# Two gated-mixer layers with MLPs and normalisations over a 256-token sequence

A Trainium2 kernel in Tile, and a series of changes to it. Each change is traced through the code, then its result is given.

The kernel streams weight matrices in chunks of four 128-row tiles through three `raw` buffers, splits each half chunk into a high and a low part on ACT and V, and multiplies the parts on PE into `acc` banks. `run()` walks the halves in order and calls `tick()` after each one until the last four; `tick()` advances generators such as `g_rs1`, `g_glow` and `g_head`, which emit the work on norms, gates and finished accumulators between the matmuls. At most one ready generator advances per tick when fewer than five are active and at most two otherwise, the first ready ones in the list; a new generator's first advance comes on top of these. Under `tc.manual_schedule()` each engine receives its instructions in the order in which they are emitted. Tiles share slots by tag: 26 for `s`, six each for `t1` and `t2`, and two PSUM banks for `tp`.

## The inputs

The reference program's inputs, by name, type and shape:

~~~text
x: float32 [1, 256, 2048]
gla_norm: float32 [1, 2048]
gla_w_in: float32 [1, 2048, 6160]
gla_w_gate_up: float32 [1, 16, 1024]
gla_b_gate: float32 [1, 1024]
gla_o_norm: float32 [1, 512]
gla_w_out: float32 [1, 2048, 2048]
s5_norm: float32 [0, 2048]
s5_w_in: float32 [0, 2048, 1024]
s5_lam_re: float32 [0, 64, 64]
s5_lam_im: float32 [0, 64, 64]
s5_log_dt: float32 [0, 64]
s5_b_re: float32 [0, 64, 64, 16]
s5_b_im: float32 [0, 64, 64, 16]
s5_c_re: float32 [0, 64, 16, 64]
s5_c_im: float32 [0, 64, 16, 64]
s5_d: float32 [0, 1024]
s5_w_out: float32 [0, 1024, 4096]
mlp_norm: float32 [1, 2048]
mlp_w_up: float32 [1, 2048, 8192]
mlp_w_down: float32 [1, 8192, 2048]
final_norm: float32 [2048]
norm_mix_g_2: float32 [1, 2048]
w_in_2: float32 [1, 2048, 14336]
gate_b_2: float32 [1, 6144]
rel_table_2: float32 [32, 8]
w_attn_o_2: float32 [1, 1024, 2048]
lru_conv_w_2: float32 [1, 4, 1024]
lru_conv_b_2: float32 [1, 1024]
lru_wa_2: float32 [1, 8, 128, 128]
lru_ba_2: float32 [1, 1024]
lru_wx_2: float32 [1, 8, 128, 128]
lru_bx_2: float32 [1, 1024]
lru_lambda_2: float32 [1, 1024]
w_lru_o_2: float32 [1, 1024, 2048]
sc_conv_w_2: float32 [1, 3, 1024]
w_sc_o_2: float32 [1, 1024, 2048]
w_out_2: float32 [1, 2048, 2048]
norm_mlp_g_2: float32 [1, 2048]
w_mlp_up_2: float32 [1, 2048, 8192]
w_mlp_down_2: float32 [1, 8192, 2048]
final_g_2: float32 [2048]
~~~

## The kernel

This version passes the check below. Parts that the changes do not touch are left out, as marked.

~~~python
import math
from contextlib import ExitStack
import numpy as np
import concourse.bass as bass
from concourse import mybir
from concourse.masks import make_identity
F32 = mybir.dt.float32
F32R = mybir.dt.float32r
AF = mybir.ActivationFunctionType
ALU = mybir.AluOpType
AX = mybir.AxisListType
D = 2048
S = 256
KB = 512
EPS = 1e-6
LOOK = 3
RAW = 3
BUDGET = 1
WARM = 8
NSLOT = 26
class Job:
    def __init__(self, w, kts, act, ev, key, need=None, pre=None, swap=False):
        self.w, self.kts, self.act, self.ev, self.key, self.swap = w, kts, act, ev, key, swap
        self.need = need or (lambda kt: ())
        self.pre = pre
def two_blocks(tc, A, out):
    nc = tc.nc
    es = ExitStack()
    with es:
        cp = es.enter_context(tc.tile_pool(name="cp", bufs=1))
        rawp = es.enter_context(tc.tile_pool(name="rawp", bufs=RAW))
        whp = es.enter_context(tc.tile_pool(name="whp", bufs=LOOK + 1))
        slp = es.enter_context(tc.tile_pool(name="slp", bufs=NSLOT))
        t2p = es.enter_context(tc.tile_pool(name="t2p", bufs=6))
        t1p = es.enter_context(tc.tile_pool(name="t1p", bufs=6))
        smp = es.enter_context(tc.tile_pool(name="smp", bufs=24))
        ps = es.enter_context(tc.tile_pool(name="ps", bufs=2, space=bass.MemoryType.PSUM))
        dr = es.enter_context(tc.tile_pool(name="dr", bufs=1, space=bass.MemoryType.DRAM))
        es.enter_context(tc.manual_schedule())
        V, ACT, PE, POOL = nc.vector, nc.scalar, nc.tensor, nc.gpsimd
        def slot(shape, dt=F32, name="s"):
            return slp.tile(shape, dt, name=name, tag="s")
        def t2(name="t2", shape=(128, 512)):
            return t2p.tile(list(shape), F32, name=name, tag="t2")
        def t1(name="t1"):
            return t1p.tile([128, 256], F32, name=name, tag="t1")
        def sm(n, name="sm"):
            return smp.tile([128, n], F32, name=name, tag="sm")
        def tpt(shape, name="tp"):
            return ps.tile(shape, F32, name=name, tag="tp", bufs=2)
        def flat(ap):
            return ap.rearrange("p a b -> p (a b)")
        active, gens = [], {}
        def start(key, gen):
            rec = [gen, None, False]
            gens[key] = rec
            active.append(rec)
            return rec
        def advance(rec):
            try:
                rec[1] = next(rec[0]) or 0
            except StopIteration:
                rec[2] = True
                active.remove(rec)
        def done(key):
            return key in gens and gens[key][2]
        def tick():
            ready = []
            for rec in list(active):
                w = rec[1]
                if w is None:
                    advance(rec)
                elif isinstance(w, tuple):
                    if done(w):
                        ready.append(rec)
                elif w > 0:
                    rec[1] -= 1
                else:
                    ready.append(rec)
            for rec in ready[:BUDGET if len(active) < 5 else BUDGET + 1]:
                advance(rec)
        def drain(key):
            rec = gens[key]
            while not rec[2]:
                if isinstance(rec[1], tuple):
                    drain(rec[1])
                advance(rec)
        xres = cp.tile([128, 2, D], F32, name="xres")
        cst = cp.tile([128, 128], F32, name="cst")
        ident = cst
        cols = cp.tile([128, 164], F32, name="cols")
        colA, colB = cols[:, 0:48], cols[:, 48:164]
        ones = cp.tile([128, 128], F32, name="ones")
        chm = cp.tile([128, 256], F32, name="chm")
        Dch = cp.tile([128, 8, 4], F32, name="Dch")
        hb2 = cp.tile([128, 16], F32, name="hb2")
        sp2 = cp.tile([128, 8], F32, name="sp2")
        offB = {n: sum(k for _, k in VEC_B[:i]) for i, (n, _) in enumerate(VEC_B)}
        def bc(n, kt):
            o = offB[n] + kt
            return colB[:, o:o + 1]
        jobs = []
        chunks, halves = [], []
        st = {"dma": 0, "split": 0}
        raws, whs = {}, {}
        def plan():
            for j in jobs:
                first = len(halves)
                for g in range(0, len(j.kts), 4):
                    ks = j.kts[g:g + 4]
                    ci = len(chunks)
                    chunks.append((j, ks))
                    for h in range(0, 4, 2):
                        halves.append([j, ci, h, ks[h:h + 2], False, False])
                halves[first][4] = True
                halves[-1][5] = True
        def dma_chunk(pieces=1, between=None):
            ci = st["dma"]
            if ci >= len(chunks):
                return
            st["dma"] += 1
            j, ks = chunks[ci]
            raw = rawp.tile([128, 4, KB], F32, name="raw")
            raws[ci] = raw
            n = 4 // pieces
            for p in range(pieces):
                k0 = ks[p * n]
                src = j.w[k0 * 128:(k0 + n) * 128, :].rearrange("(k p) n -> p k n", p=128)
                nc.sync.dma_start(raw[:, p * n:(p + 1) * n, :], src)
                if between:
                    between(p)
        def split_half(hooks=(None, None)):
            s = st["split"]
            if s >= len(halves):
                return
            st["split"] += 1
            j, ci, h = halves[s][:3]
            while st["dma"] <= ci:
                dma_chunk()
            src = raws[ci][:, h:h + 2, :]
            wh = whp.tile([128, 2, KB], F32R, name="wh")
            wl = whp.tile([128, 2, KB], F32R, name="wl")
            whs[s] = (wh, wl)
            if ci == 0:
                for i in range(2):
                    if hooks[i]:
                        hooks[i]()
                    ACT.activation(wh[:, i], src[:, i], AF.Copy)
                    V.tensor_tensor(wl[:, i], src[:, i], wh[:, i].bitcast(F32), op=ALU.subtract)
            else:
                ACT.activation(flat(wh), flat(src), AF.Copy)
                V.tensor_tensor(flat(wl), flat(src), flat(wh.bitcast(F32)), op=ALU.subtract)
            if h == 2:
                del raws[ci]
                if st["dma"] - ci <= RAW:
                    dma_chunk()
        def mm(o, l, r, a, b):
            PE.matmul(o, l, r, start=a, stop=b)
        def products(j, acc, x, wh, wl, first, last, toks=(0, 1)):
            if j.swap:
                for n in range(4):
                    c = slice(n * 128, (n + 1) * 128)
                    for i in range(2):
                        mm(acc[n], wh[:, i, c], flat(x[i]), first and i == 0, False)
                        mm(acc[n][:, 0:256], wl[:, i, c], x[i][:, 0, :], False, last and i == 1)
            else:
                for i in range(2):
                    a, b = first and i == 0, last and i == 1
                    for t in toks:
                        xh = x[i][:, 0, t * 128:(t + 1) * 128]
                        xl = x[i][:, 1, t * 128:(t + 1) * 128]
                        mm(acc[t], xh, wh[:, i], a, False)
                        mm(acc[t], xh, wl[:, i], False, False)
                        mm(acc[t], xl, wh[:, i], False, b)
        def run():
            acc = None
            for s in range(len(halves)):
                j, ci, h, ks, is_first, is_last = halves[s]
                for k in ks:
                    for key in j.need(k):
                        drain(key)
                if is_first:
                    if j.pre:
                        j.pre()
                    acc = [ps.tile([128, KB], F32, name="acc", tag="acc", bufs=6) for _ in range(4 if j.swap else 2)]
                look = min(LOOK, 1 + s // 3)
                while st["split"] <= min(s + look, len(halves) - 1):
                    split_half()
                if s == len(halves) - 4:
                    for t in range(2):
                        for q in range(s, s + 4):
                            products(j, acc, [j.act(k) for k in halves[q][3]], *whs[q], False, halves[q][5], (t,))
                        j.ev(acc, t)
                    break
                wh, wl = whs.pop(s)
                products(j, acc, [j.act(k) for k in ks], wh, wl, is_first, is_last)
                if is_last:
                    start(j.key, j.ev(acc))
                tick()
            while active:
                tick()
        def pair_transpose(src, pr, name="tp"):
            tp = tpt([128, 2, 256], name)
            for i in range(2):
                for t in range(2):
                    PE.transpose(tp[:, i, t * 128:(t + 1) * 128], src(t, 2 * pr + i), ident)
            return tp
        def act_tile(name):
            return slot([128, 2, 2, 256], F32R, name)
        def split_pair(dst, src, mul=None):
            h, l = dst[:, :, 0, :], dst[:, :, 1, :]
            if mul is None:
                ACT.activation(h, src, AF.Copy)
                V.tensor_tensor(l, src, h.bitcast(F32), op=ALU.subtract)
            else:
                ACT.activation(h, src, AF.Copy, scale=mul)
                V.scalar_tensor_tensor(l, src, mul, h.bitcast(F32), op0=ALU.mult, op1=ALU.subtract)
        def split_cols(dst, src, cols):
            for i in range(2):
                split_one(dst, src, i, cols[i])
        def split_one(dst, src, i, col):
            h, l = dst[:, i, 0, :], dst[:, i, 1, :]
            ACT.activation(h, src[:, i, :], AF.Copy, scale=col)
            V.scalar_tensor_tensor(l, src[:, i, :], col, h.bitcast(F32), op0=ALU.mult, op1=ALU.subtract)
        def g_split(src, name, b, cols=None, mul=None):
            tps = [pair_transpose(src, 0)]
            yield 0
            tps.append(pair_transpose(src, 1))
            for pr in range(2):
                d = T[name, 2 * b + pr] = act_tile("a")
                if cols is None:
                    split_pair(d, tps[pr], mul)
                else:
                    split_cols(d, tps[pr], cols[2 * pr:2 * pr + 2])
                if pr == 0:
                    yield 0
        def g_sum(acc, dst):
            for n in range(4):
                r = t1("right")
                ACT.activation(r, acc[n][:, 256:512], AF.Copy)
                V.tensor_tensor(dst[:, n, :], acc[n][:, 0:256], r, op=ALU.add)
        def over4(ap):
            return ap[:, None, :].to_broadcast([128, 4, 256])
        def g_bcast(dst, cols):
            dgs = []
            for t in range(2):
                dg = t1("diag")[:, 0:128]
                V.tensor_scalar(dg, ident, cols[:, t:t + 1], None, op0=ALU.mult)
                dgs.append(dg)
            yield 1
            tp = tpt([128, 256], "rb")
            for t in range(2):
                mm(tp[:, t * 128:(t + 1) * 128], ones, dgs[t], True, True)
            yield 0
            V.tensor_copy(dst, tp)
        def rsqrt(dst, ss, n, tag):
            w = dst.shape[1]
            v = sm(w, "v" + tag)
            V.tensor_scalar(v, ss, 1.0 / n, EPS, op0=ALU.mult, op1=ALU.add)
            sq = sm(w, "sq" + tag)
            ACT.activation(sq, v, AF.Sqrt)
            y = sm(w, "y" + tag)
            V.reciprocal(y, sq)
            z = sm(w, "z" + tag)
            V.tensor_tensor(z, y, y, op=ALU.mult)
            V.tensor_tensor(z, z, v, op=ALU.mult)
            V.tensor_scalar(z, z, -0.5, 1.5, op0=ALU.mult, op1=ALU.add)
            V.tensor_tensor(dst, y, z, op=ALU.mult)
        def xblk(t, b):
            return xres[:, t, b * KB:(b + 1) * KB]
        def xsub(t, b, i):
            return xres[:, t, b * KB + i * 128:b * KB + (i + 1) * 128]
        def sumsq(ss, t, b):
            junk = t2("junk")
            ACT.activation(junk, xblk(t, b), AF.Square, accum_out=ss[:, t, b:b + 1])
        def total(dst, ss):
            V.tensor_reduce(dst, ss, axis=AX.X, op=ALU.add)
        T = {}
        def keep(name, n):
            T[name] = cp.tile([128, n], F32, name=name)
            return T[name]
        def stats(name):
            T[name] = cp.tile([128, 2, 4], F32, name=name)
            return T[name]
        w_in = A["gla_w_in"][0]
        xd = A["x"][0].rearrange("(t p) d -> p t d", p=128)
        xtd = A["x_t"].rearrange("(k p) s -> p k s", p=128)
        def load_x(b):
            nc.sync.dma_start(xres[:, :, b * KB:(b + 1) * KB], xd[:, :, b * KB:(b + 1) * KB])
        def load_xt(b, k0=0, k1=4):
            if k0 == 0:
                T["xt", b] = slot([128, 4, 256], F32, "xt")
            nc.sync.dma_start(T["xt", b][:, k0:k1, :], xtd[:, 4 * b + k0:4 * b + k1, :])
        def prep_xt(b):
            for pr in range(2):
                d = T["x1", 2 * b + pr] = act_tile("a")
                for i in range(2):
                    split_one(d, T["xt", b][:, 2 * pr:2 * pr + 2, :], i, colA[:, 4 * b + 2 * pr + i:4 * b + 2 * pr + i + 1])
                    yield 0
        def prep_x(name, b, cols):
            yield from g_split(lambda t, i: xsub(t, b, i), name, b, cols=cols)
        def acts(name):
            return lambda k: T[name, k // 2][:, k % 2]
        def x_need(name):
            return lambda k: ((name, k // 4),) if k >= 4 else ()
        rs1 = keep("rs1", 2)
        rs1h = keep("rs1h", 2)
        R1 = keep("R1", 256)
        R1q = keep("R1q", 256)
        def g_rs1():
            yield 6
            ss = stats("ss1")
            for b in range(4):
                load_x(b)
                yield 2
            for b in range(4):
                for t in range(2):
                    sumsq(ss, t, b)
                    yield 0
            tot = sm(2, "tot1")
            total(tot, ss)
            rsqrt(rs1, tot, D, "1")
            V.tensor_scalar(rs1h, rs1, 0.5, None, op0=ALU.mult)
            yield from g_bcast(R1, rs1)
            V.tensor_scalar(R1q, R1, 1.0 / 16.0, None, op0=ALU.mult)
        def ev_q(hf):
            def f(acc):
                q = T["qT", hf] = slot([128, 4, 256], F32, "qT")
                g_sum(acc, q)
                yield ("rs1",)
                V.tensor_tensor(q, q, over4(R1q), op=ALU.mult)
            return f
        def pre_glow():
            wgl = T["wgl"] = t1p.tile([128, 16, 16], F32, name="wgl", tag="t1")
            wgu = T["wgu"] = slot([32, 1024], F32, "wgu")
            nc.sync.dma_start(wgl, w_in[:, 6144:6160].rearrange("(k p) n -> p k n", p=128))
            for i in range(2):
                nc.sync.dma_start(wgu[16 * i:16 * i + 16, :], A["gla_w_gate_up"][0])
            start(("glow",), g_glow())
        def g_glow():
            wgl, wgu = T["wgl"], T["wgu"]
            wgp = [slot([128, 8, 128], F32R, "wgp") for _ in range(2)]
            for i in range(2):
                V.memset(wgp[i].bitcast(F32), 0.0)
            yield 0
            for i in range(2):
                h = wgp[i][:, :, 0:16]
                ACT.activation(h, wgl[:, 8 * i:8 * i + 8, :], AF.Copy)
                V.tensor_tensor(wgp[i][:, :, 16:32], wgl[:, 8 * i:8 * i + 8, :], h.bitcast(F32), op=ALU.subtract)
            yield 1
            tg = tpt([128, KB], "tg")
            for k in range(16):
                mm(tg, wgp[k // 8][:, k % 8, :], flat(acts("x1")(k)), k == 0, k == 15)
            glT, gr = t1("glT"), t1("glr")
            ACT.activation(gr[0:32, :], tg[0:32, 256:512], AF.Copy)
            V.tensor_tensor(glT[0:32, :], tg[0:32, 0:256], gr[0:32, :], op=ALU.add)
            yield ("rs1",)
            E = T["E"] = [slot([128, 4, 256], F32, "E") for _ in range(2)]
            U = [slot([128, 4, 256], F32, "U") for _ in range(2)]
            for hf in range(2):
                for p in range(2):
                    z = tpt([128, 2, 256], "z")
                    for i in range(2):
                        d = 4 * hf + 2 * p + i
                        mm(z[:, i, :], wgu[0:32, d * 128:(d + 1) * 128], glT[0:32, :], True, True)
                    yield 0
                    for i in range(2):
                        V.tensor_tensor(U[hf][:, 2 * p + i, :], z[:, i, :], R1, op=ALU.mult)
                    yield 0
                for i in range(4):
                    V.tensor_scalar(U[hf][:, i, :], U[hf][:, i, :], colA[:, 40 + 4 * hf + i:41 + 4 * hf + i], None, op0=ALU.add)
                yield 0
                ACT.activation(flat(E[hf]), flat(U[hf]), AF.Abs)
                yield 0
            for hf in range(2):
                ACT.activation(flat(E[hf]), flat(E[hf]), AF.Exp, scale=-1.0)
            yield 0
            for hf in range(2):
                ACT.activation(flat(E[hf]), flat(E[hf]), AF.Ln, bias=1.0)
            yield 0
            for hf in range(2):
                V.scalar_tensor_tensor(flat(U[hf]), flat(U[hf]), 0.0, flat(E[hf]), op0=ALU.min, op1=ALU.subtract)
                yield 0
                for i in range(4):
                    V.tensor_tensor_scan(E[hf][:, i, :], chm, U[hf][:, i, :], 0.0, op0=ALU.mult, op1=ALU.add)
                    if i == 1:
                        yield 0
                yield 0
            for hf in range(2):
                e4 = E[hf].rearrange("p k (c s) -> p (k c) s", s=64)
                ACT.activation(Dch[:, 4 * hf:4 * hf + 4, :].rearrange("p k c -> p (k c)"), e4[:, :, 63], AF.Exp, scale=1.0 / 16.0)
                u4 = U[hf].rearrange("p k (c s) -> p (k c) s", s=64)
                V.tensor_tensor(u4, e4, e4[:, :, 63:64].to_broadcast([128, 16, 64]), op=ALU.subtract)
                yield 0
                ACT.activation(flat(E[hf]), flat(U[hf]), AF.Exp, scale=-1.0 / 16.0)
                yield 0
            for hf in range(2):
                V.tensor_tensor(E[hf], E[hf], over4(R1), op=ALU.mult)
                yield 0
        def ev_k(hf):
            def f(acc):
                k = T["kT", hf] = slot([128, 4, 256], F32, "kT")
                g_sum(acc, k)
                yield ("glow",)
                V.tensor_tensor(k, k, T["E"][hf], op=ALU.mult)
            return f
        def ev_v(h):
            def f(acc):
                T["v", h] = slot([128, 2, KB], F32, "v")
                ACT.activation(T["v", h][:, 0, :], acc[0], AF.Copy, scale=rs1[:, 0:1])
                V.tensor_scalar(T["v", h][:, 1, :], acc[1], rs1[:, 1:2], None, op0=ALU.mult)
                start(("head", h), g_head(h))
                yield 0
            return f
        def g_head(h):
            hf = h // 2
            yield ("k", hf)
            kT = T["kT", hf]
            k0 = (2 * h) % 4
            qc = [T["qT", hf][:, k0 + i, :] for i in range(2)]
            P = t2("P", (128, 384))
            POOL.memset(P[64:128, 0:64], 0.0)
            POOL.memset(P[64:128, 256:320], 0.0)
            sc = tpt([128, KB], "sc")
            for c in (3, 2, 1, 0):
                r0 = 64 * (c % 2)
                base = 0 if c < 2 else 128
                o = sc[r0:r0 + 64, base + 64 * c:base + 256]
                for i in range(2):
                    mm(o, kT[:, k0 + i, 64 * c:64 * c + 64], qc[i][:, 64 * c:256], i == 0, i == 1)
                if c:
                    nq = t2("qv", (128, 512)).rearrange("p (a b) -> p a b", a=2)
                    for i in range(2):
                        V.tensor_copy(nq[:, i, 64 * (c - 1):64 * c], T["qT", hf][:, k0 + i, 64 * (c - 1):64 * c])
                        V.tensor_scalar(nq[:, i, 64 * c:256], qc[i][:, 64 * c:256], Dch[:, 2 * h + i, c:c + 1], None, op0=ALU.mult)
                    qc = [nq[:, i, :] for i in range(2)]
                yield 0
            V.tensor_copy(P[0:64, 0:384], sc[0:64, 0:384])
            V.tensor_copy(P[64:128, 64:256], sc[64:128, 64:256])
            V.tensor_copy(P[64:128, 320:384], sc[64:128, 320:384])
            yield 0
            v = T["v", h]
            oh = slot([128, 2, KB], F32, "oh")
            T["oh", h] = oh
            so = sm(2, "so")
            for t in range(2):
                po = tpt([128, KB], "po")
                mm(po, P[:, t * 128:(t + 1) * 128], v[:, 0, :], True, t == 0)
                if t == 1:
                    mm(po, P[:, 256:384], v[:, 1, :], False, True)
                junk = t2("junk")
                ACT.activation(junk, po, AF.Square, accum_out=so[:, t:t + 1])
                V.tensor_copy(oh[:, t, :], po)
                if t == 0:
                    yield 0
            cc = keep(f"cc{h}", 2)
            rsqrt(cc, so, KB, "o")
            V.tensor_tensor(cc, cc, rs1h, op=ALU.mult)
        def ev_r(h):
            def f(acc):
                drain(("head", h))
                oh, cc = T["oh", h], T[f"cc{h}"]
                gt = []
                for t in range(2):
                    th = t2("th")
                    ACT.activation(th, acc[t], AF.Tanh, scale=rs1h[:, t:t + 1])
                    V.scalar_tensor_tensor(oh[:, t, :], th, 1.0, oh[:, t, :], op0=ALU.add, op1=ALU.mult)
                    V.scalar_tensor_tensor(oh[:, t, :], acc[t], cc[:, t:t + 1], oh[:, t, :], op0=ALU.mult, op1=ALU.mult)
                yield 1
                yield from g_split(lambda t, i: oh[:, t, i * 128:(i + 1) * 128], "o1", h,
                                   cols=[bc("o_norm", i) for i in range(4)])
            return f
        def norm_tail(ss, n, name, cols):
            for t in range(2):
                sumsq(ss, t, n)
            yield 0
            yield from prep_x(name, n, cols)
        def finish_norm(key, ss, names):
            def g():
                tot = sm(2, "tot")
                total(tot, ss)
                rsqrt(names[0], tot, D, "n")
                V.tensor_tensor(names[1], names[0], names[0], op=ALU.mult)
                yield 0
            start(key, g())
        def ev_out1(n):
            def f(acc):
                for t in range(2):
                    V.tensor_tensor(xblk(t, n), acc[t], xblk(t, n), op=ALU.add)
                yield 0
                yield from norm_tail(T["ss2"], n, "x2", [bc("mlp_norm", 4 * n + i) for i in range(4)])
                if n == 3:
                    finish_norm("rs2", T["ss2"], (T["rs2"], T["rs2q"]))
            return f
        def job(w, c0, nk, act, ev, key, need=None, pre=None, swap=False):
            jobs.append(Job(w[:, c0:c0 + KB], list(range(nk)), act, ev, key, need, pre, swap))
        X1 = acts("x1")
        nx1 = x_need("x1")
        job(w_in, 0, 16, X1, ev_q(0), ("q", 0), nx1, swap=True)
        job(w_in, KB, 16, X1, ev_q(1), ("q", 1), pre=pre_glow, swap=True)
        for hf in range(2):
            job(w_in, 1024 + hf * KB, 16, X1, ev_k(hf), ("k", hf), swap=True)
        for h in range(4):
            job(w_in, 2048 + h * KB, 16, X1, ev_v(h), ("v", h))
# ... lines 505 to 509 left out
        def mlp(tag, w_up, w_down, xname, xkeys, rskey, rsq, ev_last):
            for hf in range(2):
                for jn in range(8):
                    def ev(acc, hf=hf, jn=jn):
                        y = slot([128, 4, 256], F32, "up")
                        g_sum(acc, y)
                        yield 0
                        for p in range(2):
                            v = flat(y[:, 2 * p:2 * p + 2, :])
                            V.scalar_tensor_tensor(v, v, 0.0, v, op0=ALU.max, op1=ALU.mult)
                        yield 0
                        for p in range(2):
                            d = T[tag, hf, 2 * jn + p] = act_tile("h")
                            ACT.activation(d[:, :, 0, :], y[:, 2 * p:2 * p + 2, :], AF.Copy)
                        yield 0
                        for p in range(2):
                            d = T[tag, hf, 2 * jn + p]
                            V.tensor_tensor(d[:, :, 1, :], y[:, 2 * p:2 * p + 2, :], d[:, :, 0, :].bitcast(F32), op=ALU.subtract)
                    job(w_up, hf * 4096 + jn * KB, 16, acts(xname), ev, (tag + "up", hf, jn),
                        (lambda k: ((xkeys, k // 4),)) if hf == 0 and jn == 0 else None, swap=True)
                for n in range(4):
                    def lhs(k, hf=hf):
                        return T[tag, hf, k // 2][:, k % 2]
                    if hf == 0:
                        def ev(acc, n=n):
                            drain(rskey)
                            for t in range(2):
                                V.scalar_tensor_tensor(xblk(t, n), acc[t], rsq[:, t:t + 1], xblk(t, n), op0=ALU.mult, op1=ALU.add)
                            yield 0
                    else:
                        ev = ev_last(n)
                    job(w_down[hf * 4096:(hf + 1) * 4096, :], n * KB, 32, lhs, ev, (tag + "dn", hf, n),
                        (lambda k, hf=hf: ((tag + "up", hf, k // 4),)) if n == 0 else None,
                        pre=pre_dn.get((tag, hf, n)))
        def bcast(dst, ap, n):
            POOL.dma_start(dst, bass.AP(tensor=ap.tensor, offset=ap.offset, ap=[[0, 128], [1, n]]))
        pre_dn = {}
        def pre_fn():
            T["fn"] = [slot([128, 1024], F32, "fn") for _ in range(2)]
            for i in range(2):
                bcast(T["fn"][i], A["final_norm"][i * 1024:(i + 1) * 1024], 1024)
# ... lines 551 to 567 left out
        def ev_last1(n):
            def f(acc):
                for t in range(2):
                    V.scalar_tensor_tensor(xblk(t, n), acc[t], T["rs2q"][:, t:t + 1], xblk(t, n), op0=ALU.mult, op1=ALU.add)
                for t in range(2):
                    sumsq(T["ss3"], t, n)
                    V.tensor_tensor(xblk(t, n), xblk(t, n), T["fn"][n // 2][:, (n % 2) * KB:(n % 2 + 1) * KB], op=ALU.mult)
                yield 0
                yield from norm_tail(T["ss4"], n, "x3", [bc("norm_mix", 4 * n + i) for i in range(4)])
                if n == 3:
                    start(("r12",), g_r12())
            return f
# ... lines 580 to 583 left out
        def scol(j, kt):
            o = 16 + 8 * j + kt
            return colA[:, o:o + 1]
        def rows_scaled(acc, name, dst=None):
            drain(("r12",))
            d = dst if dst is not None else slot([128, 2, KB], F32, name)
            for t in range(2):
                ACT.activation(d[:, t, :], acc[t], AF.Copy, scale=r12[:, t:t + 1])
            return d
        def ev_cols(name, scale):
            def f(acc):
                d = slot([128, 4, 256], F32, "col")
                T[name] = d
                g_sum(acc, d)
                yield ("r12",)
                if scale:
                    V.tensor_tensor(d, d, over4(T[scale]), op=ALU.mult)
            return f
        def ev_sx(b):
            def f(acc):
                bs, cx = T["sb", b], T["sc", b]
                xs = slot([128, 4, 256], F32, "xs")
                g_sum(acc, xs)
                yield ("sc", b)
                yield ("sb", b)
                V.tensor_tensor(flat(cx), flat(cx), flat(xs), op=ALU.mult)
                yield 0
                for c in range(4):
                    kt = 4 * b + c
                    y, u = xs[:, c, :], cx[:, c, :]
                    V.tensor_scalar(y, u, scol(2, kt), None, op0=ALU.mult)
                    V.scalar_tensor_tensor(y[:, 1:], u[:, 0:255], scol(1, kt), y[:, 1:], op0=ALU.mult, op1=ALU.add)
                    V.scalar_tensor_tensor(y[:, 2:], u[:, 0:254], scol(0, kt), y[:, 2:], op0=ALU.mult, op1=ALU.add)
                    V.tensor_tensor(y, y, bs[:, c, :], op=ALU.mult)
                    yield 0
                for p in range(2):
                    d = T["yc", 2 * b + p] = act_tile("yc")
                    ACT.activation(d[:, :, 0, :], xs[:, 2 * p:2 * p + 2, :], AF.Copy)
                yield 0
                for p in range(2):
                    d = T["yc", 2 * b + p]
                    V.tensor_tensor(d[:, :, 1, :], xs[:, 2 * p:2 * p + 2, :], d[:, :, 0, :].bitcast(F32), op=ALU.subtract)
            return f
        def pre_lru():
            T["wa"] = slot([128, 8, 128], F32, "wa")
            T["wx"] = slot([128, 8, 128], F32, "wx")
            POOL.dma_start(T["wa"], A["lru_wa_2"][0].rearrange("g i j -> i g j"))
            POOL.dma_start(T["wx"], A["lru_wx_2"][0].rearrange("g i j -> i g j"))
# ... lines 632 to 654 left out
        def ev_xr(b):
            def f(acc):
                xs = slot([128, 4, 256], F32, "xs")
                g_sum(acc, xs)
                yield ("r12",)
                V.tensor_tensor(xs, xs, over4(T["R12"]), op=ALU.mult)
                xc = T["xc", b] = slot([128, 4, 256], F32, "xc")
                for c in range(4):
                    kt = 4 * b + c
                    u, y = xs[:, c, :], xc[:, c, :]
                    V.tensor_scalar(y, u, bc("cw3", kt), bc("cb", kt), op0=ALU.mult, op1=ALU.add)
                    for d in (1, 2, 3):
                        V.scalar_tensor_tensor(y[:, d:], u[:, 0:256 - d], bc(f"cw{3 - d}", kt), y[:, d:],
                                               op0=ALU.mult, op1=ALU.add)
                    yield 0
                yield ("lc",)
                tq = T["tq", b] = slot([128, 4, 256], F32, "tq")
                iv = T["iv", b] = slot([128, 4, 256], F32, "iv")
                for c in range(4):
                    kt = 4 * b + c
                    g = tpt([128, 2, 256], "gate")
                    mm(g[:, 0, :], T["wa"][:, kt, :], xc[:, c, :], True, True)
                    mm(g[:, 1, :], T["wx"][:, kt, :], xc[:, c, :], True, True)
                    yield 0
                    tr, ti = t1("tr"), t1("ti")
                    ACT.activation(tr, g[:, 0, :], AF.Tanh, scale=0.5, bias=hb2[:, kt:kt + 1])
                    ACT.activation(ti, g[:, 1, :], AF.Tanh, scale=0.5, bias=hb2[:, 8 + kt:9 + kt])
                    ACT.activation(tq[:, c, :], tr, AF.Tanh, scale=sp2[:, kt:kt + 1], bias=sp2[:, kt:kt + 1])
                    yield 0
                    V.scalar_tensor_tensor(xc[:, c, :], ti, 1.0, xc[:, c, :], op0=ALU.add, op1=ALU.mult)
                    V.tensor_scalar(tr, tq[:, c, :], 1.0, None, op0=ALU.add)
                    V.reciprocal(iv[:, c, :], tr)
                    yield 0
                yield 0
                ACT.activation(flat(tq), flat(tq), AF.Sqrt)
                yield 0
                for c in range(4):
                    V.tensor_tensor(tq[:, c, :], tq[:, c, :], iv[:, c, :], op=ALU.mult)
                    V.tensor_tensor(tq[:, c, :], tq[:, c, :], xc[:, c, :], op=ALU.mult)
                    V.tensor_scalar(iv[:, c, :], iv[:, c, :], 2.0, -1.0, op0=ALU.mult, op1=ALU.add)
                    V.tensor_tensor_scan(xc[:, c, :], iv[:, c, :], tq[:, c, :], 0.0, op0=ALU.mult, op1=ALU.add)
                    yield 0
            return f
        def ev_gr(b):
            def f(acc):
                gs = slot([128, 4, 256], F32, "gs")
                g_sum(acc, gs)
                yield ("r12",)
                V.tensor_tensor(gs, gs, over4(T["R12"]), op=ALU.mult)
                yield 0
                th = slot([128, 4, 256], F32, "gth")
                ACT.activation(flat(th), flat(gs), AF.Square)
                yield 0
                V.tensor_scalar(flat(th), flat(th), 0.044715, 1.0, op0=ALU.mult, op1=ALU.add)
                V.tensor_tensor(flat(th), flat(th), flat(gs), op=ALU.mult)
                yield 0
                ACT.activation(flat(th), flat(th), AF.Tanh, scale=float(math.sqrt(2.0 / math.pi)))
                yield 0
                V.scalar_tensor_tensor(flat(gs), flat(th), 1.0, flat(gs), op0=ALU.add, op1=ALU.mult)
                yield ("xr", b)
                xc = T["xc", b]
                V.scalar_tensor_tensor(flat(gs), flat(gs), 0.5, flat(xc), op0=ALU.mult, op1=ALU.mult)
                yield 0
                for p in range(2):
                    d = T["yl", 2 * b + p] = act_tile("yl")
                    ACT.activation(d[:, :, 0, :], gs[:, 2 * p:2 * p + 2, :], AF.Copy)
                yield 0
                for p in range(2):
                    d = T["yl", 2 * b + p]
                    V.tensor_tensor(d[:, :, 1, :], gs[:, 2 * p:2 * p + 2, :], d[:, :, 0, :].bitcast(F32), op=ALU.subtract)
            return f
        def gate_jobs(w_o, gcol, gi, j, ylhs, yneed, first, last):
            key = (gi, j)
            def pre():
                T["gb", key] = t2p.tile([128, KB], F32, name="gb", tag="gb", bufs=2)
                bcast(T["gb", key], A["gate_b_2"][0, gcol + j * KB:gcol + (j + 1) * KB], KB)
            def ev_g(acc):
                drain(("r12",))
                th = []
                for t in range(2):
                    z = t2("gz")
                    V.scalar_tensor_tensor(z, acc[t], r12[:, t:t + 1], T["gb", key], op0=ALU.mult, op1=ALU.add)
                    th.append(z)
                T["th", key] = th
                yield 0
                for t in range(2):
                    ACT.activation(th[t], th[t], AF.Tanh, scale=0.5)
# ... lines 742 to 760 left out
        def pre_bias():
# ... lines 762 to 765 left out
            def g():
# ... lines 767 to 772 left out
                scr = dr.tile([8, 384], F32, name="scr")
                scr2 = dr.tile([128, 3072], F32, name="scr2")
# ... lines 775 to 779 left out
        def pre_tz():
            drain(("bias",))
            T["tz"] = []
            scr = T["scr"]
            for p in range(4):
                z = slot([128, 2, 384], F32, "tz")
                o = scr.offset + 2 * p * 384
                POOL.dma_start(z[:, :, 0:128], bass.AP(tensor=scr.tensor, offset=o + 255, ap=[[3071, 128], [384, 2], [1, 128]]))
                POOL.dma_start(z[:, :, 128:384], bass.AP(tensor=scr.tensor, offset=o + 127, ap=[[3071, 128], [384, 2], [1, 256]]))
                T["tz"].append(z)
        def ev_av(b):
            def f(acc):
                v = rows_scaled(acc, "av")
                T["av", b] = v
                T["ya", 2 * b], T["ya", 2 * b + 1] = act_tile("ya"), act_tile("ya")
                for i in range(4):
                    start(("att", 4 * b + i), g_att(4 * b + i))
                yield 0
            return f
# ... lines 799 to 837 left out
        def need3(k):
            return (("m1dn", 1, k // 4),)
# ... lines 840 to 859 left out
        def ev_out2(n):
            def f(acc):
                for t in range(2):
                    V.scalar_tensor_tensor(xblk(t, n), xblk(t, n), T["r1"][:, t:t + 1], acc[t], op0=ALU.mult, op1=ALU.add)
                yield 0
                yield from norm_tail(T["ss5"], n, "x5", [bc("norm_mlp", 4 * n + i) for i in range(4)])
                if n == 3:
                    finish_norm("rs5", T["ss5"], (T["rs5"], T["rs5q"]))
            return f
        for n in range(4):
            job(A["w_out_2"][0], n * KB, 16, acts("mt"), ev_out2(n), ("out2", n), lambda k: (("y", ("a", k // 4)),))
        def pre_fg():
            T["fg"] = [slot([128, 1024], F32, "fg") for _ in range(2)]
            for i in range(2):
                bcast(T["fg"][i], A["final_g_2"][i * 1024:(i + 1) * 1024], 1024)
# ... lines 875 to 878 left out
            def fgb():
                return T["fg"][n // 2][:, (n % 2) * KB:(n % 2 + 1) * KB]
            def add(acc, t):
                V.scalar_tensor_tensor(xblk(t, n), acc[t], T["rs5q"][:, t:t + 1], xblk(t, n), op0=ALU.mult, op1=ALU.add)
            def f(acc):
                for t in range(2):
                    add(acc, t)
                yield 0
                for t in range(2):
                    sumsq(T["ss6"], t, n)
                yield 0
                for t in range(2):
                    V.tensor_tensor(xblk(t, n), xblk(t, n), fgb(), op=ALU.mult)
# ... lines 892 to 922 left out
        for p in range(2):
            T["x1", p] = act_tile("a")
        def first(k):
            split_one(T["x1", k // 2], T["xt", 0][:, k - k % 2:k - k % 2 + 2, :], k % 2, colA[:, k:k + 1])
        split_half((lambda: first(0), lambda: first(1)))
        split_half((lambda: first(2), lambda: first(3)))
        for b in range(1, 4):
            def late(b=b):
                if b > 1:
                    yield 2 * b - 3
                yield from prep_xt(b)
# ... lines 934 to 936 left out
_INS = ["x", "gla_norm", "gla_w_in", "gla_w_gate_up", "gla_b_gate", "gla_o_norm", "gla_w_out", "mlp_norm",
# ... lines 938 to 941 left out
VEC_B = [("mlp_norm", 16), ("o_norm", 4), ("norm_mix", 16), ("norm_mlp", 16), ("cw0", 8), ("cw1", 8), ("cw2", 8),
         ("cw3", 8), ("cb", 8), ("ba", 8), ("bx", 8), ("lam", 8)]
VECS = ["gla_norm", "sc_conv_w_2", "gla_b_gate", "mlp_norm", "gla_o_norm", "norm_mix_g_2", "norm_mlp_g_2",
        "lru_conv_w_2", "lru_conv_b_2", "lru_ba_2", "lru_bx_2", "lru_lambda_2"]
def laid_out(host):
    cols = [host[n].reshape(-1, 128).T for n in VECS]
    return {"x_t": np.ascontiguousarray(host["x"][0].T), "c_cols": np.ascontiguousarray(np.concatenate(cols, axis=1))}
def constants():
    onehot = np.zeros((32, 384), np.float32)
    for i in range(256):
        n = 255 - i
        b = n if n < 16 else min(31, 16 + int(math.log(n / 16) / math.log(8) * 16 + 1e-9))
        onehot[b, i] = 1.0
    return {"c_onehot": onehot}
def kernel(**inputs):
# ... lines 957 to 965 left out
    for n, a in host.items():
        arrays[f"in_{n}"] = a
        aps[n] = nc.dram_tensor(f"in_{n}", a.shape, mybir.dt.from_np(a.dtype), kind="ExternalInput").ap()
    out = nc.dram_tensor("out_0", (1, S, D), F32, kind="ExternalOutput").ap()
# ... lines 970 to 974 left out
~~~

## The check

Each version is built for the chip and then run in the instruction-level simulator with its race detector on. The run must end, and the outputs must be finite and agree with the reference within bounds. A version can fail by a data race (a PSUM bank conflict among them), a semaphore race, a deadlock, NaN or inf, wrong values, a read of memory that it has not written, or a refusal by the build. The simulator fills memory that was never written with NaN and refuses most reads of bytes that still belong to an earlier tile. Tile gives a tile its slot at its first write; tiles of one tag take their slots in the order in which the code first writes them, while other ready work may be reordered; a deadlock over slots is found when the kernel is built.

## Change 1, to the kernel above

~~~diff
--- before.py
+++ after.py
@@ -438,7 +438,7 @@
             V.tensor_copy(P[0:64, 0:384], sc[0:64, 0:384])
             V.tensor_copy(P[64:128, 64:256], sc[64:128, 64:256])
             V.tensor_copy(P[64:128, 320:384], sc[64:128, 320:384])
-            yield 0
+            yield 1
             v = T["v", h]
             oh = slot([128, 2, KB], F32, "oh")
             T["oh", h] = oh
~~~

In `g_head`, the pause between the copies from `sc` into `P` and the `po` matmuls goes from `yield 0` to `yield 1`, so the second part of each head is emitted one tick later. Two things are to be checked: whether `P` keeps its `t2` slot until the `po` matmuls without any earlier-emitted instruction waiting for that slot, and whether `oh` gets its `s` slot without a circular wait.

Heads 0, 1 and 2 hold three `P` and at most three `qv`, six of six `t2` slots, so nothing waits on `P`. `oh` joins eight `x1`, two `qT`, two `kT` and four `v` tiles, 17 of 26 slots.

Let tick s follow half s. `yield 6`, four loads three ticks apart, eight `sumsq` and the broadcast end `g_rs1` at tick 30. `g_glow` takes 27 advances, 31 to 57; both `ev_k` finish at 58; head 0 emits `sc` at 59 to 62 and its copies at 63. There the last `v` job makes five active, two advance, and head 1 writes its `sc`.

At 64 `yield 1` idles head 0 and head 2 writes `sc` into the slot head 0 freed. At 65 head 0's `po` wants one of the two `tp` slots. Head 1's `sc` still needs its matmuls for `c` 1 and 0, emitted behind `po`, and under `tc.manual_schedule()` PE keeps the order in which they are emitted. The circle closes.

Verdict: it deadlocks.

Result: the version deadlocked.

~~~text
DeadlockException: Deadlock detected!
Tile po_1744 (needed by I-1745, InstMatmult from kernel.py::158) is waiting for a slot of tag 'tp' of pool 'ps' (bufs=2); all of that tag's slots are held by sc_1680, sc_1718.
Tile raw_1760 (needed by I-1761, InstDMACopy from kernel.py::129) is waiting for a slot of tag 'raw' (without tag= or offset=, a tile's tag is its name) of pool 'rawp' (bufs=3); all of that tag's slots are held by raw_1591, raw_1639, raw_1694.
If the tiles on a line above must be live at the same time, raise bufs= for their tag or give some of them another tag.
  line 970, in kernel: with _tile.TileContext(nc) as tc:
~~~

## Change 2, to the kernel above

~~~diff
--- before.py
+++ after.py
@@ -310,13 +310,14 @@
         def g_rs1():
             yield 6
             ss = stats("ss1")
-            for b in range(4):
-                load_x(b)
-                yield 2
-            for b in range(4):
-                for t in range(2):
-                    sumsq(ss, t, b)
-                    yield 0
+            for b in range(5):
+                if b < 4:
+                    load_x(b)
+                yield 0
+                if b:
+                    sumsq(ss, 0, b - 1)
+                    yield 0
+                    sumsq(ss, 1, b - 1)
             tot = sm(2, "tot1")
             total(tot, ss)
             rsqrt(rs1, tot, D, "1")
@@ -332,9 +333,9 @@
             return f
         def pre_glow():
             wgl = T["wgl"] = t1p.tile([128, 16, 16], F32, name="wgl", tag="t1")
-            wgu = T["wgu"] = slot([32, 1024], F32, "wgu")
+            wgu = T["wgu"] = slot([96, 1024], F32, "wgu")
             nc.sync.dma_start(wgl, w_in[:, 6144:6160].rearrange("(k p) n -> p k n", p=128))
-            for i in range(2):
+            for i in range(6):
                 nc.sync.dma_start(wgu[16 * i:16 * i + 16, :], A["gla_w_gate_up"][0])
             start(("glow",), g_glow())
         def g_glow():
@@ -347,13 +348,23 @@
                 h = wgp[i][:, :, 0:16]
                 ACT.activation(h, wgl[:, 8 * i:8 * i + 8, :], AF.Copy)
                 V.tensor_tensor(wgp[i][:, :, 16:32], wgl[:, 8 * i:8 * i + 8, :], h.bitcast(F32), op=ALU.subtract)
+                for r in (32, 64):
+                    ACT.activation(wgp[i][:, :, r:r + 32], wgp[i][:, :, 0:32].bitcast(F32), AF.Copy)
+            yield 0
+            wgr = slot([96, 1024], F32R, "wgr")
+            ACT.activation(wgr, wgu, AF.Copy)
+            V.tensor_tensor(wgr[64:96, :], wgu[64:96, :], wgr[64:96, :].bitcast(F32), op=ALU.subtract)
             yield 1
             tg = tpt([128, KB], "tg")
             for k in range(16):
                 mm(tg, wgp[k // 8][:, k % 8, :], flat(acts("x1")(k)), k == 0, k == 15)
             glT, gr = t1("glT"), t1("glr")
-            ACT.activation(gr[0:32, :], tg[0:32, 256:512], AF.Copy)
-            V.tensor_tensor(glT[0:32, :], tg[0:32, 0:256], gr[0:32, :], op=ALU.add)
+            ACT.activation(gr[0:96, :], tg[0:96, 256:512], AF.Copy)
+            V.tensor_tensor(glT[0:96, :], tg[0:96, 0:256], gr[0:96, :], op=ALU.add)
+            yield 0
+            glh = t1p.tile([128, 256], F32R, name="glh", tag="t1")
+            ACT.activation(glh[0:96, :], glT[0:96, :], AF.Copy)
+            V.tensor_tensor(glh[32:64, :], glT[32:64, :], glh[32:64, :].bitcast(F32), op=ALU.subtract)
             yield ("rs1",)
             E = T["E"] = [slot([128, 4, 256], F32, "E") for _ in range(2)]
             U = [slot([128, 4, 256], F32, "U") for _ in range(2)]
@@ -362,7 +373,7 @@
                     z = tpt([128, 2, 256], "z")
                     for i in range(2):
                         d = 4 * hf + 2 * p + i
-                        mm(z[:, i, :], wgu[0:32, d * 128:(d + 1) * 128], glT[0:32, :], True, True)
+                        mm(z[:, i, :], wgr[:, d * 128:(d + 1) * 128], glh[0:96, :], True, True)
                     yield 0
                     for i in range(2):
                         V.tensor_tensor(U[hf][:, 2 * p + i, :], z[:, i, :], R1, op=ALU.mult)
@@ -438,7 +449,7 @@
             V.tensor_copy(P[0:64, 0:384], sc[0:64, 0:384])
             V.tensor_copy(P[64:128, 64:256], sc[64:128, 64:256])
             V.tensor_copy(P[64:128, 320:384], sc[64:128, 320:384])
-            yield 0
+            yield 1
             v = T["v", h]
             oh = slot([128, 2, KB], F32, "oh")
             T["oh", h] = oh
~~~

The change interleaves `load_x` with `sumsq` in `g_rs1`, computes the gate matmul from 96-row split operands `wgr` and `glh`, and lengthens one pause in `g_head`. Two things are to be checked: whether no `t1` tile emitted before the `z` matmuls needs the slot that `glh` holds across `yield ("rs1",)`, and whether the three 32-row blocks of `wgr` and `glh` pair into the intended product.

`g_rs1` now alternates loads and `sumsq`, one advance per tick from tick 7 (tick s follows half s), idles at 17 and ends at 19. The `diag` tiles are written at 16 and read by the `rb` matmuls at 18; `glh` is written at 24, when `("rs1",)` is already done, and `z` last reads it at 33. Between them only four `right` tiles are emitted, at 31, each freed by its own add, so the five other `t1` slots suffice.

`wgu` holds six copies of the 16-row gate matrix, and `wgp` columns 0 to 31 recur at 32 and 64, so `glT` is three equal 32-row blocks. `wgr` holds rounded, rounded, remainder; `glh` holds rounded, remainder, rounded. The three products are high by high, high by low, and low by high.

Head 0 copies `sc` at 58 and idles at 59 with four active, so one advances: head 1 writes its `sc`. At 60 `po` takes the second of two `tp` slots. Heads 1 and 2 idle at 66 and 73, again with four active. Head 3 idles last, with fewer than five active, so at most one other `tp` tile is emitted there and `po` takes the slot that its `sc` freed.

Verdict: it passes the check.

Result: the version passed the check.

## Change 3, on top of change 2

~~~diff
--- before.py
+++ after.py
@@ -156,13 +156,23 @@
                     dma_chunk()
         def mm(o, l, r, a, b):
             PE.matmul(o, l, r, start=a, stop=b)
-        def products(j, acc, x, wh, wl, first, last, toks=(0, 1)):
+        def swapped(s, acc, x, wh, wl, first, last):
+            def long(n, i):
+                mm(acc[n], wh[:, i, n * 128:(n + 1) * 128], flat(x[i]), first and i == 0, last and i == 1)
+            def short(n, i):
+                mm(acc[n][:, 0:256], wl[:, i, n * 128:(n + 1) * 128], x[i][:, 0, :], False, False)
+            both = [(n, i) for n in range(4) for i in range(2)]
+            if s < 2:
+                order = [(f, n, i) for i in range(2) for f in (long, short) for n in range(4)]
+            elif first:
+                order = [(f, n, i) for n in range(4) for f in (long, short) for i in range(2)]
+            else:
+                order = [(f, n, i) for f in ((long, short) if s % 2 == 0 else (short, long)) for n, i in both]
+            for f, n, i in order:
+                f(n, i)
+        def products(s, j, acc, x, wh, wl, first, last, toks=(0, 1)):
             if j.swap:
-                for n in range(4):
-                    c = slice(n * 128, (n + 1) * 128)
-                    for i in range(2):
-                        mm(acc[n], wh[:, i, c], flat(x[i]), first and i == 0, False)
-                        mm(acc[n][:, 0:256], wl[:, i, c], x[i][:, 0, :], False, last and i == 1)
+                swapped(s, acc, x, wh, wl, first, last)
             else:
                 for i in range(2):
                     a, b = first and i == 0, last and i == 1
@@ -189,11 +199,11 @@
                 if s == len(halves) - 4:
                     for t in range(2):
                         for q in range(s, s + 4):
-                            products(j, acc, [j.act(k) for k in halves[q][3]], *whs[q], False, halves[q][5], (t,))
+                            products(q, j, acc, [j.act(k) for k in halves[q][3]], *whs[q], False, halves[q][5], (t,))
                         j.ev(acc, t)
                     break
                 wh, wl = whs.pop(s)
-                products(j, acc, [j.act(k) for k in ks], wh, wl, is_first, is_last)
+                products(s, j, acc, [j.act(k) for k in ks], wh, wl, is_first, is_last)
                 if is_last:
                     start(j.key, j.ev(acc))
                 tick()
@@ -362,7 +372,7 @@
             ACT.activation(gr[0:96, :], tg[0:96, 256:512], AF.Copy)
             V.tensor_tensor(glT[0:96, :], tg[0:96, 0:256], gr[0:96, :], op=ALU.add)
             yield 0
-            glh = t1p.tile([128, 256], F32R, name="glh", tag="t1")
+            glh = slot([128, 256], F32R, "glh")
             ACT.activation(glh[0:96, :], glT[0:96, :], AF.Copy)
             V.tensor_tensor(glh[32:64, :], glT[32:64, :], glh[32:64, :].bitcast(F32), op=ALU.subtract)
             yield ("rs1",)
@@ -373,7 +383,7 @@
                     z = tpt([128, 2, 256], "z")
                     for i in range(2):
                         d = 4 * hf + 2 * p + i
-                        mm(z[:, i, :], wgr[:, d * 128:(d + 1) * 128], glh[0:96, :], True, True)
+                        mm(z[:, i, :], wgu[0:32, d * 128:(d + 1) * 128], glT[0:32, :], True, True)
                     yield 0
                     for i in range(2):
                         V.tensor_tensor(U[hf][:, 2 * p + i, :], z[:, i, :], R1, op=ALU.mult)
~~~

The change reorders the swapped matmuls through `swapped`, moves the stop flag to `long`, allocates `glh` with `slot`, and returns the `z` matmuls to `wgu` and `glT`. Two things are to be checked: whether `glT` can hold its `t1` slot until the `z` matmuls without a circular wait, and whether each `acc[n]` group begins with its start matmul and ends with its stop matmul in every order.

`glT` is written at tick 23 (tick s follows half s), four ticks after `g_rs1` ended, and the `z` matmuls read it at 25, 27, 31 and 33. `glr` is freed by the add that writes `glT`, and the four `right` tiles emitted at 31 are each freed by their own add, which reads `acc`. Five of six `t1` slots turn over beside `glT`, and `glh` now lies in `s` with no reader after its split, so no circle forms.

`long(n, 0)` carries start and `long(n, 1)` carries stop. `plan` makes two halves of every four-tile chunk, so each job opens on an even s and closes on an odd one. Half 0 runs all four `long(n, 0)` before any `short`; later opening halves run `long(n, 0)` first for each n. The `short` writes touch columns 0:256, inside the 512 that the opening `long` wrote. A closing half has odd s of at least 7, so `short` runs before `long`, and `long(n, 1)` is the last write of `acc[n]`.

Verdict: it passes the check.

Result: the version passed the check.

## Change 4, on top of change 2

~~~diff
--- before.py
+++ after.py
@@ -310,14 +310,13 @@
         def g_rs1():
             yield 6
             ss = stats("ss1")
-            for b in range(5):
-                if b < 4:
-                    load_x(b)
-                yield 0
-                if b:
-                    sumsq(ss, 0, b - 1)
-                    yield 0
-                    sumsq(ss, 1, b - 1)
+            for b in range(4):
+                load_x(b)
+                yield 2
+            for b in range(4):
+                for t in range(2):
+                    sumsq(ss, t, b)
+                    yield 0
             tot = sm(2, "tot1")
             total(tot, ss)
             rsqrt(rs1, tot, D, "1")
~~~

The change restores the earlier `g_rs1`, which issues all four `load_x` calls with `yield 2` between them and then runs `sumsq` one call per step. Two things are to be checked: whether the `right` and `diag` tiles emitted before `rs1` is done can all get `t1` slots while `glh` waits for the `z` matmuls, and whether the 26 `s` slots suffice while `wgr` stays live.

`glh` is emitted at tick 15, where tick s follows half s, and read last by the `z` matmuls of tick 39. Between them come four `right` tiles at 23, two `diag` at 27 and four `right` at 31, each freed inside its own generator; five of six `t1` slots serve them. `wgu` is last read at 11, by the split into `wgr`; at 39 eight `x1`, two each of `qT`, `kT`, `E` and `U`, `wgr` and the first `v` make 18 of 26 `s` slots.

The restored loops end `g_rs1` at tick 30: loads at 7, 10, 13, 16, `sumsq` at 19 to 26, the broadcast at 27 to 30. `g_glow` runs to 57, both `ev_k` to 58, head 0's `sc` from 59 to 62, its copies at 63.

The last `v` job ends at 63: five are active, two advance, head 1 writes `sc`. At 64 the pause `yield 1` idles head 0 and head 2's `sc` takes its freed slot. Both `tp` slots are held when head 0 emits `po` at 65, and head 1's remaining `sc` matmuls stand behind `po` on PE. None can move.

Verdict: it deadlocks.

Result: the version deadlocked.

~~~text
DeadlockException: Deadlock detected!
Tile po_1758 (needed by I-1759, InstMatmult from kernel.py::158) is waiting for a slot of tag 'tp' of pool 'ps' (bufs=2); all of that tag's slots are held by sc_1694, sc_1732.
Tile raw_1774 (needed by I-1775, InstDMACopy from kernel.py::129) is waiting for a slot of tag 'raw' (without tag= or offset=, a tile's tag is its name) of pool 'rawp' (bufs=3); all of that tag's slots are held by raw_1605, raw_1653, raw_1708.
If the tiles on a line above must be live at the same time, raise bufs= for their tag or give some of them another tag.
  line 980, in kernel: with _tile.TileContext(nc) as tc:
~~~

## Change 5, to the kernel above

~~~diff
--- before.py
+++ after.py
@@ -352,8 +352,12 @@
             for k in range(16):
                 mm(tg, wgp[k // 8][:, k % 8, :], flat(acts("x1")(k)), k == 0, k == 15)
             glT, gr = t1("glT"), t1("glr")
-            ACT.activation(gr[0:32, :], tg[0:32, 256:512], AF.Copy)
-            V.tensor_tensor(glT[0:32, :], tg[0:32, 0:256], gr[0:32, :], op=ALU.add)
+            ACT.activation(gr[0:96, :], tg[0:96, 256:512], AF.Copy)
+            V.tensor_tensor(glT[0:96, :], tg[0:96, 0:256], gr[0:96, :], op=ALU.add)
+            yield 0
+            glh = t1p.tile([128, 256], F32R, name="glh", tag="t1")
+            ACT.activation(glh[0:96, :], glT[0:96, :], AF.Copy)
+            V.tensor_tensor(glh[32:64, :], glT[32:64, :], glh[32:64, :].bitcast(F32), op=ALU.subtract)
             yield ("rs1",)
             E = T["E"] = [slot([128, 4, 256], F32, "E") for _ in range(2)]
             U = [slot([128, 4, 256], F32, "U") for _ in range(2)]
@@ -438,7 +442,7 @@
             V.tensor_copy(P[0:64, 0:384], sc[0:64, 0:384])
             V.tensor_copy(P[64:128, 64:256], sc[64:128, 64:256])
             V.tensor_copy(P[64:128, 320:384], sc[64:128, 320:384])
-            yield 0
+            yield 1
             v = T["v", h]
             oh = slot([128, 2, KB], F32, "oh")
             T["oh", h] = oh
~~~

The change widens the `gr` and `glT` operations to 96 partitions, adds a split tile `glh` under tag `t1` that the `z` matmuls do not read, and lengthens one pause in `g_head`. Two things are to be checked: whether `glT` can keep its `t1` slot across `yield ("rs1",)` with `glh` in the same rotation and no circular wait, and whether rows 32 to 95 of `tg` hold written, finite values.

`glT` is written at tick 11, where tick s follows half s, and last read by `z` at 39. `glh` is written at 12 and nothing after its split reads it, so its slot frees after its two instructions; `right` tiles at 15, 23 and 31 and `diag` at 27 are freed inside their generators. Five `t1` slots rotate beside `glT` without a circle. `V.memset(wgp[i].bitcast(F32), 0.0)` clears all 128 columns and only 0 to 31 are rewritten, so rows 32 to 95 of `tg` are written zeros.

`g_rs1` ends at 30, after loads from 7 and `sumsq` from 19. `g_glow` takes 27 advances to 57, both `ev_k` end at 58, and head 0 spends 59 to 62 on `sc` and 63 on its copies. The last `v` job ends at 63: five are active, two advance, head 1 writes `sc`.

At 64 `yield 1` idles head 0, and head 2's `sc` takes its freed `tp` slot. At 65 `po` of head 0 finds both slots held by `sc` tiles whose remaining matmuls are emitted behind it on PE. Nothing can free a slot.

Verdict: it deadlocks.

Result: the version deadlocked.

~~~text
DeadlockException: Deadlock detected!
Tile po_1747 (needed by I-1748, InstMatmult from kernel.py::158) is waiting for a slot of tag 'tp' of pool 'ps' (bufs=2); all of that tag's slots are held by sc_1683, sc_1721.
Tile raw_1763 (needed by I-1764, InstDMACopy from kernel.py::129) is waiting for a slot of tag 'raw' (without tag= or offset=, a tile's tag is its name) of pool 'rawp' (bufs=3); all of that tag's slots are held by raw_1594, raw_1642, raw_1697.
If the tiles on a line above must be live at the same time, raise bufs= for their tag or give some of them another tag.
  line 974, in kernel: with _tile.TileContext(nc) as tc:
~~~
